# A change to a kernel

A Trainium2 kernel in raw Bass for eight cores. Each change is traced through the code before it is run; then its result is given, and at the end why.

## The inputs

From the reference program:

~~~python
D_MODEL = 1024
BATCH = 8
SEQ = 4096
DEPTH = 1
HEAD_DIM = 64
MIX_WIDTH = D_MODEL
ATT_WIDTH = MIX_WIDTH // 2
CONV_WIDTH = MIX_WIDTH - ATT_WIDTH
N_ATT_HEADS = ATT_WIDTH // HEAD_DIM
N_CONV_GROUPS = CONV_WIDTH // HEAD_DIM
N_GROUPS = N_ATT_HEADS + N_CONV_GROUPS
CONV_K = 3
D_FF = 256 * ((8 * D_MODEL // 3 + 255) // 256)
Q_BLOCK = 128
N_MOD = 9
EPS = 1e-6
IN_COLS = 3 * ATT_WIDTH + N_ATT_HEADS + 3 * CONV_WIDTH
def setup_inputs(seed: int = 0) -> dict:
    key = jax.random.key(seed)
    ks = jax.random.split(key, 20)
    f32 = jnp.float32
    D = D_MODEL
    def nrm(k, shape, fan_in):
        return jax.random.normal(k, shape, f32) * (fan_in ** -0.5)
    def gain(k, n):
        return 1.0 + 0.02 * jax.random.normal(k, (n,), f32)
    return {
        "x": jax.random.normal(ks[0], (BATCH, SEQ, D), f32),
        "c": jax.random.normal(ks[1], (BATCH, D), f32),
        "ada_w": nrm(ks[2], (D, N_MOD * D), D),
        "ada_b": 0.02 * jax.random.normal(ks[3], (N_MOD * D,), f32),
        "norm1_g": gain(ks[4], D),
        "ffn1_w_gate": nrm(ks[5], (D, D_FF), D),
        "ffn1_w_up": nrm(ks[6], (D, D_FF), D),
        "ffn1_w_down": nrm(ks[7], (D_FF, D), D_FF),
        "norm2_g": gain(ks[8], D),
        "w_in": nrm(ks[9], (D, IN_COLS), D),
        "forget_bias": 3.0 + 3.0 * jax.random.uniform(ks[10], (N_ATT_HEADS,), f32),
        "conv_w": nrm(ks[11], (CONV_K, CONV_WIDTH), CONV_K),
        "group_norm_g": gain(ks[12], MIX_WIDTH),
        "w_out": nrm(ks[13], (MIX_WIDTH, D), MIX_WIDTH),
        "norm3_g": gain(ks[14], D),
        "ffn2_w_gate": nrm(ks[15], (D, D_FF), D),
        "ffn2_w_up": nrm(ks[16], (D, D_FF), D),
        "ffn2_w_down": nrm(ks[17], (D_FF, D), D_FF),
        "final_g": gain(ks[18], D),
    }
~~~

## The kernel

This version passes the check below. Parts that the changes do not touch are left out, as marked.

~~~python
from contextlib import ExitStack
import numpy as np
import concourse.bass as bass
import concourse.mybir as mybir
from concourse.bass_utils import run_bass_kernel_spmd
F32 = mybir.dt.float32
BF16 = mybir.dt.bfloat16
AF = mybir.ActivationFunctionType
ALU = mybir.AluOpType
NB = 8
TB = 512
NFC = 22
EPS = 1e-6
# ... lines 14 to 27 left out
    def wait_ge(self, sem, n):
        if n > self.seen.get(id(sem), 0):
            self.e.wait_ge(sem, n)
            self.seen[id(sem)] = n
# ... lines 32 to 37 left out
        self.end = {}
# ... lines 39 to 44 left out
        before = self.until.get(b)
# ... lines 46 to 48 left out
        self.end[name] = len(self.end) + 1
    def tile(self, name):
        return self.banks[self.bank[name]]
WIDE = (0, 1, 2, 3, 4, 5, 6, 7)
FRING = (6, 7)
EARLY = 4
FRING4 = (2, 6, 3, 7)
def build_program():
# ... lines 57 to 82 left out
    hm_d = dscr("hms", [NB, 128, 8 * TB])
    with ExitStack() as st:
        base = [nc.sbuf_base + (-nc.sbuf_base) % 64]
        def at(name, off, shape, dt):
            return nc.alloc_sbuf_tensor_at(name, shape, dt, offset=off)
# ... lines 88 to 91 left out
        def sem(name):
            return st.enter_context(nc.semaphore(name))
# ... lines 94 to 96 left out
        KT = at("KT", o_arena, [128, 4, 8 * TB], BF16)
        Vc = at("Vc", o_arena + 32768, [128, 32, 4, 132], BF16)
        qT = at("qT", o_arena + 66560, [128, 4, TB], BF16)
        yT = at("yT", o_arena + 70656, [128, 8, TB], BF16)
# ... lines 101 to 111 left out
        actT = at("actT", o_act, [128, 12, TB], BF16)
        hF = at("hF", o_act + 12288, [128, 8, TB], BF16)
        gnr = at("gnr", o_act + 20480, [128, TB], F32)
        h7 = at("h7", o_act, [128, 8, TB], BF16)
# ... lines 116 to 118 left out
        pt = [at(f"pt{k}", o_pt + 1024 * k, [128, TB], BF16) for k in range(6)]
        sl = [at(f"sl{k}", o_pt + 3072 + 1024 * k, [128, TB], BF16) for k in range(3)]
        csb = at("csb", o_pt, [128, TB], F32)
        y1 = [at(f"y1{k}", o_pt + 2048 + 2048 * k, [128, TB], F32) for k in range(2)]
# ... lines 123 to 128 stand in the diff
        o_gsrc = room(8192)
        gsrc = [at(f"gsrc{k}", o_gsrc + 2048 * k, [128, TB], F32) for k in range(4)]
        ada_late = [at(f"ada_late{k}", o_gsrc + 4096 * k, [128, 1024], F32) for k in range(2)]
        rs = [at(f"rs{k}", room(2048), [128, TB], F32) for k in range(2)]
# ... lines 133 to 136 left out
        blk_b = at("blk_b", room(256), [128, 128], BF16)
# ... lines 138 to 140 left out
        vecs = at("vecs_s", room(240), [128, 60], F32)
# ... lines 142 to 158 left out
        assert base[0] <= nc.sbuf_usable_end, (base[0], nc.sbuf_usable_end)
# ... lines 160 to 166 left out
        d_vecs, d_ccol, d_adab = sem("d_vecs"), sem("d_ccol"), sem("d_adab")
        d_ada = [sem(f"d_ada{k}") for k in range(5)]
        d_adl = [sem(f"d_adl{k}") for k in range(2)]
        d_adg = [sem(f"d_adg{k}") for k in range(2)]
# ... lines 171 to 177 stand in the diff
        pe_done = sem("pe_done")
        p_const, p_ones = sem("p_const"), sem("p_ones")
        a_scol, a_sq, a_ln, a_rs = sem("a_scol"), sem("a_sq"), sem("a_ln"), sem("a_rs")
        a_h1, a_h2, a_h3 = sem("a_h1"), sem("a_h2"), sem("a_h3")
        a_silu, a_th, a_csb, a_bsb, a_y1 = sem("a_silu"), sem("a_th"), sem("a_csb"), sem("a_bsb"), sem("a_y1")
        a_gsq, a_gln, a_grs, a_q, a_v = sem("a_gsq"), sem("a_gln"), sem("a_grs"), sem("a_q"), sem("a_v")
        a_gcs, a_gcl, a_gcr = sem("a_gcs"), sem("a_gcl"), sem("a_gcr")
        a_ez, a_ez2, a_f, a_p = sem("a_ez"), sem("a_ez2"), sem("a_f"), sem("a_p")
        v_ada, v_modc, v_mods = sem("v_ada"), sem("v_modc"), sem("v_mods")
        v_nm1, v_nm2, v_nm3, v_fx = sem("v_nm1"), sem("v_nm2"), sem("v_nm3"), sem("v_fx")
# ... lines 188 to 194 stand in the diff
        unit1_no = {}
        unit1_end = {}
        closed = {}
        norm_no = {}
        def nkb_of(i):
            return 4 * i + 4
        def pair_steps(i):
            return [(pr, kb) for pr in range(4) for kb in range(nkb_of(i))]
        def step0(i):
            return sum(4 * nkb_of(j) for j in range(i))
        def norms_in_order():
            order = [("n1", 0), ("n1", 1), ("n1", 2)]
# ... lines 207 to 215 left out
        def ada_at(i, t):
            if i == 0:
                return range(32 + 16 * min(t, 11) // 11, 32 + 16 * min(t + 1, 11) // 11)
            if i == 1:
                return range(48 + 32 * t // NFC, 48 + 32 * (t + 1) // NFC)
            t += NFC * (i - 3)
            return range(80 + 64 * max(0, t) // 88, min(144, 80 + 64 * max(0, t + 1) // 88))
        def later(i, t, n):
            return (i + (t + n) // NFC, (t + n) % NFC)
        HALF_AT = {}
        LOAD_AT = {}
        for i_ in range(NB):
            for t_ in range(NFC):
                for k_ in ada_at(i_, t_):
                    if k_ % 8 == 7:
# ... lines 231 to 236 stand in the diff
            norm_no[name] = m
            sq_before[name] = 8 * m
        def tensor_program(e):
            pe = Eng(e)
            def open_group(name, sem, n, bank=None):
                before = G.take(name, G.next(WIDE) if bank is None else bank, sem, n)
                if before is not None:
                    pe.wait_ge(before[0], before[1])
                return G.tile(name)
            def close_group(mm, name):
                mm.then_inc(pe_done, 1)
                G.close(name)
# ... lines 249 to 253 left out
            def unit_used(name, group):
                unit_end[unit_no[name]] = G.end[group]
            def mod_half(n):
                v, hc = n // 2, n % 2
                pe.wait_ge(v_ada, 8 * n + 8)
                ps = open_group(("mod", v, hc), v_modc, n + 1)
                for f in range(4):
                    mm = e.matmul(ps[:, f:f + 1], mod_acc[n % 2][:, f * 128:(f + 1) * 128], ones_f[:, 0:1],
                                  start=True, stop=True)
                close_group(mm, ("mod", v, hc))
            def norm_stats(kind, i):
                m = norm_no[(kind, i)]
                ps = open_group((kind, i), a_ln, m + 1)
                for dc in range(8):
                    pe.wait_ge(a_sq, sq_before[(kind, i)] + dc + 1)
                    mm = e.matmul(ps[:], mean_b[:], sq[dc][:], start=(dc == 0), stop=(dc == 7))
                close_group(mm, (kind, i))
            def ffn1(i):
                for h, (f0, nf) in enumerate(FH):
                    for fc in range(f0, f0 + nf):
                        n = NFC * i + fc
                        for kind, W, sem in (("g1", W1g, a_silu), ("u1", W1u, v_act)):
                            if i == 0 and fc % 2 == 0:
                                pe.wait_ge(d_w1[fc + (kind == "u1")], 16)
                            ps = open_group((kind, i, fc), sem, n + 1)
                            for kc in range(8):
                                pe.wait_ge(a_h1, 8 * i + kc + 1)
                                mm = e.matmul(ps[:], W[:, fc, kc, :], hT[:, kc, :], start=(kc == 0), stop=(kc == 7))
# ... lines 282 to 286 left out
                        if fc == 20:
                            norm_stats("n1", i + 1)
                    for dc in range(8):
                        m = 16 * i + 8 * h + dc
                        ps = open_group(("d1", i, h, dc), v_dn1, m + 1)
# ... lines 292 to 294 left out
                            pe.wait_ge(d_ws1[dc], 16 * (2 * i + h - 1))
                        dv = wd1[m % NSLOT1][:, 0:nf * 128].rearrange("p (j d) -> p j d", j=nf)
                        for j in range(nf):
# ... lines 298 to 308 stand in the diff
                    pe.wait_ge(d_hml, 16 * i)
                v0v = unit(("in", i, 4))[:, 0:2048].rearrange("p (k f) -> p k f", k=8)
                v1v = unit(("in", i, 5))[:, 0:2112].rearrange("p (k f) -> p k f", k=8)
                for tt in range(4):
                    n = 4 * i + tt
                    for what, wv, nw, sem in (("v0", v0v, 256, a_v), ("v1", v1v, 264, v_v)):
                        ps = open_group((what, i, tt), sem, n + 1)
                        for kc in range(8):
                            if i == 0:
                                pe.wait_ge(a_h1, 8 * NB + kc + 1)
                            mm = e.matmul(ps[:, 0:nw], hT[:, kc, tt * 128:(tt + 1) * 128], wv[:, kc, :],
                                          start=(kc == 0), stop=(kc == 7))
# ... lines 321 to 323 left out
                for u in range(4):
                    wname = ("in", i, u)
                    wv = unit(wname)[:, 0:2048].rearrange("p (k f) -> p k f", k=8)
                    for s_ in range(2):
                        j = 2 * (u % 2) + s_
                        ps = open_group(("qk", i, u, s_), a_q if u < 2 else v_k, 4 * i + j + 1)
                        for kc in range(8):
                            mm = e.matmul(ps[:], wv[:, kc, s_ * 128:(s_ + 1) * 128], hT[:, kc, :],
# ... lines 332 to 339 left out
                    if u == 2:
# ... lines 341 to 343 left out
                        mm = e.matmul(ps[:, 32:64], ones_f[:], sp_[:].rearrange("p a h -> p (a h)"),
                                      start=True, stop=True)
                        close_group(mm, ("cum", i))
                for cc in range(4):
                    for what, u0, sem in (("C", 8, a_csb), ("X", 10, v_u), ("B", 6, a_bsb)):
                        wname = ("in", i, u0 + cc // 2)
                        wv = unit(wname)[:, 0:2048].rearrange("p (k f) -> p k f", k=8)
                        ps = open_group((what, i, cc), sem, 4 * i + cc + 1)
                        for kc in range(8):
                            mm = e.matmul(ps[:], wv[:, kc, (cc % 2) * 128:(cc % 2 + 1) * 128], hT[:, kc, :],
# ... lines 354 to 356 left out
            def ffn2(i, rings):
                for h, (f0, nf) in enumerate(FH):
                    for j in range(nf):
                        fc = f0 + j
                        n = NFC * i + fc
                        for kind, sem in (("g2", v_sg), ("u2", v_act2)):
                            wname = (kind, i, fc // 2)
                            wv = unit(wname)[:, 0:2048].rearrange("p (k f) -> p k f", k=8)
                            ps = open_group((kind, i, fc), sem, n + 1, G.next(rings[-1]))
                            for kc in range(8):
                                pe.wait_ge(a_h3, 8 * i + kc + 1)
                                mm = e.matmul(ps[:], wv[:, kc, (fc % 2) * 128:(fc % 2 + 1) * 128], hF[:, kc, :],
# ... lines 369 to 372 left out
                                yield (kind, i, fc) if kc == 7 else None
                    for dc in range(8):
                        wname = ("d2", i, h, dc)
                        dv = unit(wname)[:, 0:nf * 128].rearrange("p (j d) -> p j d", j=nf)
                        ps = open_group(("d2", i, h, dc), v_dn2, 16 * i + 8 * h + dc + 1, G.next(rings[-1]))
                        for j in range(nf):
                            pe.wait_ge(v_act2, NFC * i + f0 + j + 1)
                            mm = e.matmul(ps[:], dv[:, j, :], actT[:, j, :], start=(j == 0), stop=(j == nf - 1))
                            if j == nf - 1:
                                close_group(mm, ("d2", i, h, dc))
                                unit_used(wname, ("d2", i, h, dc))
                            yield ("d2", i, h, dc) if j == nf - 1 else None
# ... lines 385 to 391 stand in the diff
                    while done[0] < upto:
                        name = next(fgen)
                        done[0] += 1
                        if name is not None:
                            closed.setdefault(key, []).append(name)
                def qk(s):
                    pr, kb = steps[s]
                    dq = kb - 4 * i
# ... lines 400 to 406 stand in the diff
                        ps = open_group(("s", i, s, half), a_p, 2 * (step0(i) + s) + half + 1, 2 * t + half)
                        both.append(ps)
                    for half in range(2):
                        b0 = 64 * half
                        mm = e.matmul(both[half][:, n0:TB], KT[b0:b0 + 64, pr, kb * 128:(kb + 1) * 128],
                                      qT[b0:b0 + 64, pr, n0:TB], start=True, stop=(dq < 0))
                        if dq < 0:
                            close_group(mm, ("s", i, s, half))
                    if dq >= 0:
                        for half in range(2):
                            mm = e.matmul(both[half][:, n0:n0 + 128], ident_b[:], mask_b[:], start=False, stop=True)
                            close_group(mm, ("s", i, s, half))
                def pv(s):
                    pr, kb = steps[s]
                    n0 = max(0, kb - 4 * i) * 128
                    for half in range(2):
                        k = 2 * (step0(i) + s) + half
                        if kb == 0:
                            open_group(("po", i, pr, half), v_po, 8 * i + 2 * pr + half + 1, 4 + half)
                        po = G.tile(("po", i, pr, half))
# ... lines 427 to 430 left out
                        c0 = 2 * half
                        mm = e.matmul(po[:, n0:TB], Vc[:, kb, pr, c0:c0 + 128], pt[(2 * s + half) % 6][:, n0:TB],
                                      start=(kb == 0), stop=(kb == nkb - 1))
# ... lines 434 to 466 stand in the diff
                gn_att(3)
                if i > 0:
                    fill(total + TAIL, (i, last))
# ... lines 470 to 485 stand in the diff
            norm_stats("n1", 0)
            for n in range(4):
                mod_half(n)
# ... lines 489 to 494 left out
            for n, name in enumerate(rest):
# ... lines 496 to 505 left out
        def scalar_program(e):
            act = Eng(e)
            def group(name):
                act.wait_ge(pe_done, G.end[name])
                return G.tile(name)
            def square(kind, i, dc):
                name = (kind, i)
# ... lines 513 to 526 stand in the diff
                if m > 0:
                    act.wait_ge(pe_done, G.end[NORMS[m - 1]])
                e.activation(sq[dc][:], xb[i % 2][:, dc, :], AF.Square).then_inc(a_sq, 1)
            def rstd(kind, i):
                m = norm_no[(kind, i)]
                r = rs[0] if kind in ("n1", "n3") else rs[1]
                ps = group((kind, i))
                if kind == "n1":
                    act.wait_ge(v_nm1, 8 * i)
                elif kind == "n2":
                    act.wait_ge(v_nm2, 8 * (i - 1))
                elif kind == "n3":
                    act.wait_ge(v_nm1, 8 * NB + 8)
                    act.wait_ge(v_nm3, 8 * i)
                else:
                    act.wait_ge(v_nm2, 8 * (NB - 1))
                    act.wait_ge(v_fx, 8 * i)
                e.activation(r[:], ps[:], AF.Ln, bias=EPS, scale=1.0).then_inc(a_ln, 1)
                act.wait_ge(a_ln, m + 1)
                e.activation(r[:], r[:], AF.Exp, scale=-0.5).then_inc(a_rs, 1)
            def h1(i):
                if i > 0:
                    act.wait_ge(pe_done, G.end[("u1", i - 1, NFC - 1)])
                for dc in range(8):
                    act.wait_ge(v_nm1, 8 * i + dc + 1)
                    c0 = dc if i < NB else 24 + dc
                    e.activation(hT[:, dc, :], nt[dc % 2][:], AF.Identity, bias=modc[:, c0:c0 + 1],
                                 scale=1.0).then_inc(a_h1, 1)
            def h2(i, dc):
                n = 8 * (i - 1) + dc
                act.wait_ge(v_nm2, n + 1)
                if i < NB - 1:
                    dst = sq[dc][:]
                else:
# ... lines 561 to 570 stand in the diff
                    act.wait_ge(d_hm7, 16)
                e.activation(hF[:, dc, :], nt[dc % 2][:], AF.Identity, bias=modc[:, 48 + dc:49 + dc],
                             scale=1.0).then_inc(a_h3, 1)
            def load_rows(i, t):
# ... lines 575 to 577 left out
            def ffn1(i):
                for fc in range(NFC):
                    n = NFC * i + fc
                    ps = group(("g1", i, fc))
# ... lines 582 to 585 left out
                        square("n2", i - 1, 2 * fc - 2)
                        square("n2", i - 1, 2 * fc - 1)
                    if i > 1 and fc == 6:
                        rstd("n2", i - 1)
# ... lines 590 to 627 stand in the diff
                kind, j = ("n2", NB - 1) if i == 0 else ("n3", i - 1)
                def norm_h(dc):
                    if i == 0:
                        h2(j, dc)
# ... lines 632 to 636 left out
                for tt in range(4):
                    n = 4 * i + tt
                    ps = group(("v0", i, tt))
# ... lines 640 to 643 left out
                e.activation(ez[:], ez[:], AF.Exp, scale=-1.0).then_inc(a_ez, 1)
                act.wait_ge(a_ez, i + 1)
                e.activation(ez[:], ez[:], AF.Ln, bias=1.0, scale=1.0).then_inc(a_ez2, 1)
# ... lines 647 to 653 left out
                for cc in range(4):
# ... lines 655 to 658 left out
                    if cc == 0:
                        act.wait_ge(v_g, 8 * i + 8)
                        act.wait_ge(v_po, 8 * i)
                        e.activation(fsc[:], fval[:], AF.Exp, scale=-0.5).then_inc(a_f, 1)
                    ps = group(("B", i, cc))
                    act.wait_ge(v_yT, 12 * i)
                    e.copy(gsrc[cc][:], ps[:]).then_inc(a_bsb, 1)
                    act.wait_ge(v_u, m + 1)
                    e.activation(y1[cc % 2][:], ubuf[cc % 2][:, 2:TB + 2], AF.Identity,
                                 scale=vecs[:, 48 + cc:49 + cc]).then_inc(a_y1, 1)
            def tanh(name):
                _, i, fc = name
                n = NFC * i + fc
                ps = group(name)
                act.wait_ge(v_sg, n - 1)
                e.activation(th[n % 2][:], ps[:], AF.Tanh, scale=0.5).then_inc(a_th, 1)
            def tanhs(key):
                for name in closed.get(key, ()):
# ... lines 677 to 687 stand in the diff
                steps = pair_steps(i)
                nkb = nkb_of(i)
                act.wait_ge(v_bias, i + 1)
                for s, (pr, kb) in enumerate(steps):
                    n0 = max(0, kb - 4 * i) * 128
                    if s == 0:
                        act.wait_ge(v_u, 4 * i + 4)
                    elif s <= 2:
                        act.wait_ge(v_cv, 4 * i + 2 + s)
                    for half in range(2):
                        k = 2 * (step0(i) + s) + half
                        h = 2 * pr + half
# ... lines 700 to 724 stand in the diff
                        square("nf", i - 1, dc)
                    rstd("nf", i - 1)
                for dc in range(8):
# ... lines 728 to 731 left out
            for dc in range(8):
                square("n1", 0, dc)
            rstd("n1", 0)
# ... lines 735 to 754 left out
        def vector_program(e):
            dve = Eng(e)
            def group(name):
                dve.wait_ge(pe_done, G.end[name])
                return G.tile(name)
            def ada_row(k):
                n, kc, p = k // 8, k % 8, k // 2
# ... lines 762 to 771 left out
                if kc == 0:
                    if n >= 2:
                        dve.wait_ge(pe_done, G.end[("mod", (n - 2) // 2, n % 2)])
                    e.tensor_scalar(acc[:], aw, scol[:, kc:kc + 1], None, ALU.mult).then_inc(v_ada, 1)
                else:
                    dve.wait_ge(v_ada, k)
                    e.scalar_tensor_tensor(acc[:], aw, scol[:, kc:kc + 1], acc[:],
                                           ALU.mult, ALU.add).then_inc(v_ada, 1)
            def mod_half(n):
                v, hc = n // 2, n % 2
# ... lines 782 to 799 left out
            def mod_derive(l):
                e.scalar_tensor_tensor(acol[:, l * 8:(l + 1) * 8], modc[:, (3 * l + 1) * 8:(3 * l + 2) * 8], 1.0,
                                       vecs[:, l * 8:(l + 1) * 8], ALU.add, ALU.mult).then_inc(v_mods, 1)
            def mod_gate(l):
                e.tensor_scalar(gcol[:, l * 8:(l + 1) * 8], modc[:, (3 * l + 2) * 8:(3 * l + 3) * 8],
                                (0.5, 1.0, 0.25)[l], None, ALU.mult).then_inc(v_mods, 1)
            def nm(kind, i, dc):
                m = norm_no[(kind, i)]
                if kind == "n1":
                    l, r, sem, h, n = (0 if i < NB else 1), rs[0], v_nm1, a_h1, 8 * i + dc
                elif kind == "n2":
                    l, r, sem, h, n = 1, rs[1], v_nm2, a_h2, 8 * (i - 1) + dc
                else:
                    l, r, sem, h, n = 2, rs[0], v_nm3, a_h3, 8 * i + dc
# ... lines 814 to 816 left out
                e.scalar_tensor_tensor(nt[dc % 2][:], xb[i % 2][:, dc, :], acol[:, l * 8 + dc:l * 8 + dc + 1],
                                       r[:], ALU.mult, ALU.mult).then_inc(sem, 1)
            def nt_free(kind, i):
                if kind == "n1":
                    dve.wait_ge(a_h1, 8 * i + 8)
                elif kind == "n2":
                    dve.wait_ge(a_h2, 8 * i)
# ... lines 824 to 830 left out
            def ffn1(i):
                for h, (f0, nf) in enumerate(FH):
                    if h == 1:
                        dve.wait_ge(pe_done, G.end[("d1", i, 0, 7)])
                    elif i > 0:
                        dve.wait_ge(pe_done, G.end[("d1", i - 1, 1, 7)])
                    for fc in range(f0, f0 + nf):
# ... lines 838 to 840 left out
                        e.tensor_tensor(actT[:, fc - f0, :], ps[:], sl[n % 3][:], ALU.mult).then_inc(v_act, 1)
# ... lines 842 to 848 left out
                    if h == 1:
                        if i > 1:
                            nt_free("n2", i - 1)
                        else:
                            nt_free("n1", i)
                        for dc in range(8):
                            nm("n1", i + 1, dc)
                    dve.wait_ge(v_mods, 2)
                    for dc in range(8):
                        ps = group(("d1", i, h, dc))
                        if h == 1:
# ... lines 860 to 869 stand in the diff
                e.scalar_tensor_tensor(xb[i % 2][:, dc, :], xb[i % 2][:, dc, :], vecs[:, 24 + dc:25 + dc],
                                       rs[1][:], ALU.mult, ALU.mult).then_inc(v_fx, 1)
            def in_proj(i):
                for tt in range(4):
                    n = 4 * i + tt
                    ps = group(("v1", i, tt))
                    e.tensor_tensor(fz[:, tt, :], ps[:, 256:264], vecs[:, 52:60], ALU.add).then_inc(v_f, 1)
# ... lines 877 to 879 left out
                dve.wait_ge(v_f, 4 * i + 4)
                e.tensor_scalar(sp_[:], fz[:], -1.0, 0.0, ALU.mult, ALU.max).then_inc(v_z, 1)
                e.scalar_tensor_tensor(ez[:], fz[:], -1.0, fz[:], ALU.mult, ALU.max).then_inc(v_z, 1)
# ... lines 883 to 891 left out
                if i > 0:
                    dve.wait_ge(v_mods, 5)
                    dve.wait_ge(v_yT, 12 * i)
# ... lines 895 to 912 left out
                nkb = nkb_of(i)
                e.scalar_tensor_tensor(biasT[:, 0:nkb, :], mid2[:, None, :].broadcast_to([128, nkb, 8]), -0.5,
                                       Gall[:, 0:nkb, :], ALU.mult, ALU.add).then_inc(v_bias, 1)
                e.tensor_tensor(fval[:], fval[:], mid2[:, None, :].broadcast_to([128, 4, 8]),
                                ALU.subtract).then_inc(v_g, 1)
                for u in range(2, 4):
                    for s_ in range(2):
                        j = 2 * (u % 2) + s_
                        ps = group(("qk", i, u, s_))
                        e.tensor_copy(KT[:, j, i * TB:(i + 1) * TB], ps[:]).then_inc(v_k, 1)
                for cc in range(4):
# ... lines 924 to 930 left out
                    e.tensor_tensor(u[:, 2:TB + 2], ps[:], csb[:], ALU.mult).then_inc(v_u, 1)
# ... lines 932 to 935 left out
                    e.scalar_tensor_tensor(y[:], u[:, 1:TB + 1], vecs[:, 44 + cc:45 + cc], y[:],
                                           ALU.mult, ALU.add).then_inc(v_c1, 1)
                    e.tensor_copy(hist[:, cc, :], u[:, TB:TB + 2]).then_inc(v_hist, 1)
                    dve.wait_ge(v_c1, m + 1)
                    e.scalar_tensor_tensor(y[:], u[:, 0:TB], vecs[:, 40 + cc:41 + cc], y[:],
                                           ALU.mult, ALU.add).then_inc(v_c2, 1)
# ... lines 942 to 944 left out
                    e.tensor_tensor(b[:], b[:], y[:], ALU.mult).then_inc(v_cv, 1)
            def ffn2_part(key):
                for name in closed.get(key, ()):
                    i = name[1]
                    ps = group(name)
                    if name[0] == "g2":
                        n = NFC * i + name[2]
                        dve.wait_ge(a_th, n + 1)
                        e.scalar_tensor_tensor(sg2[n % 2][:], th[n % 2][:], 1.0, ps[:],
                                               ALU.add, ALU.mult).then_inc(v_sg, 1)
                    elif name[0] == "u2":
# ... lines 956 to 958 left out
                        if name[2] == 12:
                            dve.wait_ge(pe_done, G.end[("d2", i, 0, 7)])
                        e.tensor_tensor(actT[:, name[2] - f0, :], ps[:], sg2[n % 2][:],
                                        ALU.mult).then_inc(v_act2, 1)
                    else:
                        _, i, h, dc = name
                        dve.wait_ge(v_mods, 6)
                        if h == 1:
                            dve.wait_ge(v_dn2, 16 * i + dc + 1)
                        e.scalar_tensor_tensor(xb[i % 2][:, dc, :], ps[:], gcol[:, 16 + dc:17 + dc],
# ... lines 969 to 976 stand in the diff
                    ps = group(("po", i, pr, half))
                    e.tensor_tensor(osb[half][0:np_, :].rearrange("p (a t) -> p a t", a=4),
# ... lines 979 to 984 stand in the diff
                for half in range(2):
                    b0 = 64 * half
                    e.scalar_tensor_tensor(yT[b0:b0 + 64, pr, :], osb[half][b0:b0 + 64, :],
                                           vecs[b0:b0 + 64, 32 + pr:33 + pr], gnr[b0:b0 + 64, :],
                                           ALU.mult, ALU.mult).then_inc(v_yT, 1)
            def attention(i):
                steps = pair_steps(i)
                nkb = nkb_of(i)
# ... lines 993 to 1010 stand in the diff
                    dve.wait_ge(d_x1l[i % 2], 16 * ((i + 1) // 2))
                for dc in range(8):
                    ps = group(("out", i, dc))
                    e.scalar_tensor_tensor(xb[i % 2][:, dc, :], ps[:], gcol[:, 8 + dc:9 + dc],
                                           xb[i % 2][:, dc, :], ALU.mult, ALU.add).then_inc(v_out, 1)
# ... lines 1016 to 1038 left out
            dve.wait_ge(v_yT, 12 * NB)
# ... lines 1040 to 1050 left out
        def sync_program(e):
# ... lines 1052 to 1055 left out
            def load_d1(i, h):
                nf = FH[h][1]
                for dc in range(8):
                    m = 16 * i + 8 * h + dc
                    sp.wait_ge(pe_done, G.end[("d1", (m - 8) // 16, (m - 8) // 8 % 2, dc)])
# ... lines 1061 to 1069 left out
            def load(name, src, ncol, source):
                n = unit_no[name]
                if n >= NSLOT:
                    sp.wait_ge(pe_done, unit_end[n - NSLOT])
# ... lines 1074 to 1128 left out
        def gpsimd_program(e):
            gp = Eng(e)
            count = [0]
            def const(op):
                op.then_inc(p_const, 1)
                count[0] += 1
                gp.wait_ge(p_const, count[0])
            def load_w1(u):
                src = w1g_d if u % 2 == 0 else w1u_d
                W = W1g if u % 2 == 0 else W1u
# ... lines 1139 to 1165 left out
            def cast_d1(h):
                nf = FH[h][1]
                for dc in range(8):
                    if h == 1:
                        gp.wait_ge(pe_done, G.end[("d1", 0, 0, dc)])
                        gp.wait_ge(d_s1s[dc], 16)
                    elif dc >= 5:
                        gp.wait_ge(v_ada, 32)
                    e.dma_start(out=wd1[dc][:, 0:nf * 128],
                                in_=w1d_d[h * 8 + dc][:, 0:nf * 128]).then_inc(d_wc1[dc], 16)
            def conv(name, out_ap, in_ap):
                c = conv_no[name] = len(conv_no)
                if c >= 8:
                    gp.wait_ge(d_conv[c % 8], 16 * (c // 8))
# ... lines 1180 to 1182 left out
            for h, (f0, nf) in enumerate(FH):
# ... lines 1184 to 1187 left out
            gp.wait_ge(v_ada, 28)
            for u in range(12):
                load_w1(u)
            cast_d1(0)
# ... lines 1192 to 1208 stand in the diff
            def load_x1(i):
                if i == 1:
                    gp.wait_ge(d_x1s[1], 16 * (NB // 2))
                    gp.wait_ge(v_nm2, 8 * (NB - 1))
                else:
                    gp.wait_ge(d_out[i % 2], 16 * (i // 2))
                e.dma_start(out=xb[i % 2][:].rearrange("p a t -> p (a t)"), in_=x1_d[i]).then_inc(d_x1l[i % 2], 16)
            def store_out(i):
                gp.wait_ge(v_fx, 8 * i + 8)
                e.dma_start(out=out_d[i], in_=xb[i % 2][:].rearrange("p a t -> p (a t)")).then_inc(d_out[i % 2], 16)
            gp.wait_ge(a_h2, 8 * (NB - 1))
            e.dma_start(out=hm_d[NB - 1], in_=h7[:].rearrange("p a t -> p (a t)")).then_inc(d_hm7, 16)
# ... lines 1221 to 1228 left out
            for dc in range(8):
                gp.wait_ge(v_fx, 8 * (NB - 1) + dc + 1)
                e.dma_start(out=out_d[NB - 1][:, dc * TB:(dc + 1) * TB], in_=xb[(NB - 1) % 2][:, dc, :]).then_inc(d_out[1], 16)
            gp.wait_ge(d_out[0], 16 * (NB // 2))
            gp.wait_ge(d_out[1], 16 * (NB // 2 - 1 + 8))
# ... lines 1234 to 1250 left out
        for dc in range(8):
# ... lines 1252 to 1254 left out
def kernel(x, c, ada_w, ada_b, norm1_g, ffn1_w_gate, ffn1_w_up, ffn1_w_down,
# ... lines 1256 to 1260 left out
    vecs = np.zeros((128, 60), np.float32)
# ... lines 1262 to 1295 left out
~~~

## The check

Each version is built for the chip and then run in the instruction-level simulator with its race detector on. The run must end, and the outputs must be finite and agree with the reference within bounds. A version can fail by a data race, a semaphore race, a deadlock, NaN or inf, wrong values, a read of memory that it has not written, or a refusal by the build. The simulator fills memory that was never written with NaN and refuses most reads of bytes that still belong to an earlier tile. The race detector takes semaphore waits and drains, with what follows from them, as order. Queue order serves between TensorE's matmuls and transposes, except in the row-tile case below; on another engine it does not order a compute instruction's write after an earlier compute instruction's read, whatever the distance. It also counts as data races, when nothing orders them, two engines on one PSUM bank and 32-partition quadrant, reads included; two matmuls from different row tiles of one tiling mode into one bank and quadrant; and two Pool instructions in which different Q7 cores both read or both write the same 16 partitions, the cores being counted from each operand's start partition. A wait on an engine's compute instruction covers its earlier compute instructions. Most reads of SBUF or PSUM bytes last written under another tensor's name are refused, padding included.

## Change 1, to the kernel above

~~~diff
--- before.py
+++ after.py
@@ -123,6 +123,7 @@
         o_osb = room(4096)
         osb = [at(f"osb{k}", o_osb + 2048 * k, [128, TB], F32) for k in range(2)]
         o_sq = room(4096)
+        sq4 = [at(f"sq4{k}", (o_sq, o_osb)[k], [128, 4 * TB], BF16) for k in range(2)]
         sq = [at(f"sq{k}", (o_sq if k < 4 else o_osb) + 1024 * (k % 4), [128, TB], BF16) for k in range(8)]
         nt = [at(f"nt{k}", room(2048), [128, TB], F32) for k in range(2)]
         osq = [at(f"osq{k}", o_sq + 1024 * k, [128, TB], BF16) for k in range(2)]
@@ -171,7 +172,7 @@
         d_x = [sem(f"d_x{k}") for k in range(2)]
         d_x1s = [sem(f"d_x1s{k}") for k in range(2)]
         d_x1l = [sem(f"d_x1l{k}") for k in range(2)]
-        d_hms = [sem(f"d_hms{k}") for k in range(8)]
+        d_hms = [sem(f"d_hms{k}") for k in range(2)]
         d_hm7 = sem("d_hm7")
         d_hml = sem("d_hml")
         d_out = [sem(f"d_out{k}") for k in range(2)]
@@ -188,7 +189,7 @@
         v_act, v_dn1, v_sg, v_act2, v_dn2 = sem("v_act"), sem("v_dn1"), sem("v_sg"), sem("v_act2"), sem("v_dn2")
         v_u, v_c1, v_c2, v_hist, v_cv = sem("v_u"), sem("v_c1"), sem("v_c2"), sem("v_hist"), sem("v_cv")
         v_yT, v_k, v_z, v_v, v_cum, v_g = sem("v_yT"), sem("v_k"), sem("v_z"), sem("v_v"), sem("v_cum"), sem("v_g")
-        v_bias, v_po, v_out, v_f = sem("v_bias"), sem("v_po"), sem("v_out"), sem("v_f")
+        v_bias, v_po, v_out, v_f, v_gsq = sem("v_bias"), sem("v_po"), sem("v_out"), sem("v_f"), sem("v_gsq")
         G = Banks(pbanks)
         unit_no = {}
         unit_end = {}
@@ -231,6 +232,9 @@
                         HALF_AT[later(i_, t_, 2 if i_ > 0 else 1)] = k_ // 8
                     if k_ % 2 == 1 and 24 <= k_ // 2 + 2 < 72:
                         LOAD_AT.setdefault(later(i_, t_, 1), []).append(k_ // 2 + 2)
+        KORDER = (0, 4, 1, 5, 2, 6, 7, 3)
+        YT_AT = [2, 5, 8, 11, 3, 6, 9, 12]
+        NLATE = 6
         NORMS = norms_in_order()
         sq_before = {}
         for m, name in enumerate(NORMS):
@@ -298,11 +302,6 @@
                             pe.wait_ge(v_act, NFC * i + f0 + j + 1)
                             mm = e.matmul(ps[:], dv[:, j, :], actT[:, j, :], start=(j == 0), stop=(j == nf - 1))
                         close_group(mm, ("d1", i, h, dc))
-            def gn_conv(i, n):
-                pe.wait_ge(a_gcs, 4 * i + n + 1)
-                ps = open_group(("gc", i, n), a_gcl, 4 * i + n + 1, n % 2 if i <= EARLY else 2 * (n % 2))
-                mm = e.matmul(ps[:], blk_b[:], sq[n % 2][:], start=True, stop=True)
-                close_group(mm, ("gc", i, n))
             tile_no = [0]
             def in_proj(i):
                 if i > 0:
@@ -385,7 +384,7 @@
             def attention(i):
                 steps = pair_steps(i)
                 nkb = nkb_of(i)
-                rings = [FRING4 if i <= EARLY else FRING]
+                rings = [FRING4 if 1 <= i <= EARLY else FRING]
                 fgen = ffn2(i - 1, rings) if i > 0 else iter(())
                 done = [0]
                 def fill(upto, key):
@@ -400,7 +399,7 @@
                     n0 = max(0, dq) * 128
                     pe.wait_ge(a_q, 4 * i + pr + 1)
                     pe.wait_ge(v_k, 4 * (kb // 4) + pr + 1)
-                    t = tile_no[0] % 2 if i > EARLY else 0
+                    t = 0 if 1 <= i <= EARLY else tile_no[0] % 2
                     tile_no[0] += 1
                     both = []
                     for half in range(2):
@@ -434,33 +433,34 @@
                         if kb == nkb - 1:
                             close_group(mm, ("po", i, pr, half))
                 def gn_att(pr):
-                    pe.wait_ge(a_gsq, 8 * i + 2 * pr + 2)
-                    t = tile_no[0] % 2 if i > EARLY else 0
+                    if i == 0:
+                        pe.wait_ge(v_gsq, 2 * pr + 2)
+                    else:
+                        pe.wait_ge(a_gsq, 8 * (i - 1) + 2 * pr + 2)
+                    t = 0 if 1 <= i <= EARLY else tile_no[0] % 2
                     tile_no[0] += 1
                     ps = open_group(("ga", i, pr), a_gln, 4 * i + pr + 1, 2 * t)
                     e.matmul(ps[:], wa_b[0:65, :], osq[0][0:65, :], start=True, stop=False)
                     mm = e.matmul(ps[:], wb_b[:], osq[1][:], start=False, stop=True)
                     close_group(mm, ("ga", i, pr))
+                    pe.wait_ge(a_gcs, 4 * i + pr + 1)
+                    ps = open_group(("gc", i, pr), a_gcl, 4 * i + pr + 1, 2 * t + 1)
+                    mm = e.matmul(ps[:], blk_b[:], sq[2][:], start=True, stop=True)
+                    close_group(mm, ("gc", i, pr))
                 total = 528 - TAIL if i > 0 else 0
                 if i == NB - 1:
                     total = 528 - TAIL - REST
                 qk(0)
                 for s in range(len(steps)):
-                    if s + 1 < len(steps) and i > EARLY:
+                    if s + 1 < len(steps) and not 1 <= i <= EARLY:
                         qk(s + 1)
                     fill(total * (2 * s + 1) // (2 * len(steps)), (i, s))
-                    if s + 1 < len(steps) and i <= EARLY:
+                    if s + 1 < len(steps) and 1 <= i <= EARLY:
                         qk(s + 1)
                     pv(s)
                     fill(total * (2 * s + 2) // (2 * len(steps)), (i, s))
                     if s >= nkb and s % nkb == 2:
                         gn_att(s // nkb - 1)
-                    if s == 3 or (s == 5 and i > 0):
-                        gn_conv(i, s - 3)
-                        gn_conv(i, s - 2)
-                        if i == 0:
-                            gn_conv(i, 2)
-                            gn_conv(i, 3)
                 last = len(steps)
                 if i > 0:
                     fill(total + TAIL // 2, (i, last))
@@ -470,16 +470,25 @@
                 rings.append(WIDE)
                 return fgen
             def out_proj(i):
-                for dc in range(8):
+                def part(dc, n0, n1):
                     wname = ("o", i, dc // 2)
                     wv = unit(wname)[:, 0:2048].rearrange("p (k f) -> p k f", k=8)
-                    ps = open_group(("out", i, dc), v_out, 8 * i + dc + 1)
-                    for n_, kc in enumerate((4, 5, 6, 7, 0, 1, 2, 3)):
-                        pe.wait_ge(v_yT, 12 * i + (kc - 3 if kc >= 4 else 4 + 2 * kc + 2))
+                    if n0 == 0:
+                        open_group(("out", i, dc), v_out, 8 * i + dc + 1)
+                    ps = G.tile(("out", i, dc))
+                    for n_ in range(n0, n1):
+                        kc = KORDER[n_]
+                        pe.wait_ge(v_yT, 12 * i + YT_AT[kc])
                         mm = e.matmul(ps[:], wv[:, kc, (dc % 2) * 128:(dc % 2 + 1) * 128], yT[:, kc, :],
                                       start=(n_ == 0), stop=(n_ == 7))
-                    close_group(mm, ("out", i, dc))
-                    unit_used(wname, ("out", i, dc))
+                    if n1 == 8:
+                        close_group(mm, ("out", i, dc))
+                        unit_used(wname, ("out", i, dc))
+                for dc in range(8):
+                    if dc == 0:
+                        for d in range(4):
+                            part(d, 0, NLATE)
+                    part(dc, NLATE if dc < 4 else 0, 8)
                     if dc == 2 and 0 < i < NB - 1:
                         norm_stats("nf", i - 1)
             pe.wait_ge(p_const, N_CONST)
@@ -513,14 +522,14 @@
                 if kind == "n1":
                     act.wait_ge(d_x[i % 2], 16 * (i // 2 + 1))
                     if i >= 3:
-                        act.wait_ge(d_hms[dc], 16 * (i - 2))
+                        act.wait_ge(d_hms[dc // 4], 16 * (i - 2))
                 elif kind == "n2":
                     act.wait_ge(v_dn1, 16 * i + 8 + dc + 1)
                 elif kind == "n3":
-                    act.wait_ge(pe_done, G.end[("ga", i, 3)])
+                    act.wait_ge(pe_done, G.end[("gc", i, 3)])
                     act.wait_ge(v_out, 8 * i + dc + 1)
                 else:
-                    act.wait_ge(pe_done, G.end[("ga", min(i + 1, NB - 1), 3)])
+                    act.wait_ge(pe_done, G.end[("gc", min(i + 1, NB - 1), 3)])
                     act.wait_ge(v_yT, 12 * min(i + 2, NB))
                     act.wait_ge(v_dn2, 16 * i + 8 + dc + 1)
                 m = norm_no[name]
@@ -561,10 +570,6 @@
                     dst = h7[:, dc, :]
                 e.activation(dst, nt[dc % 2][:], AF.Identity, bias=modc[:, 24 + dc:25 + dc],
                              scale=1.0).then_inc(a_h2, 1)
-            def store_h2(i, dc):
-                n = 8 * (i - 1) + dc
-                act.wait_ge(a_h2, n + 1)
-                e.dma_start(out=hm_d[i][:, dc * TB:(dc + 1) * TB], in_=sq[dc][:]).then_inc(d_hms[dc], 16)
             def h3(i, dc):
                 act.wait_ge(v_nm3, 8 * i + dc + 1)
                 if i == 0 and dc == 0:
@@ -590,38 +595,35 @@
                     if i > 1 and 7 <= fc <= 10:
                         h2(i - 1, 2 * fc - 14)
                         h2(i - 1, 2 * fc - 13)
-                    if i > 1 and 8 <= fc <= 11:
-                        store_h2(i - 1, 2 * fc - 16)
-                        store_h2(i - 1, 2 * fc - 15)
                     if 16 <= fc <= 19:
                         square("n1", i + 1, 2 * fc - 32)
                         square("n1", i + 1, 2 * fc - 31)
                 rstd("n1", i + 1)
                 h1(i + 1)
-            gcr = [nt[0], nt[1], rs[0], rs[1]]
             def gc_square(i, n):
                 act.wait_ge(v_cv, 4 * i + n + 1)
-                if n >= 2:
-                    act.wait_ge(pe_done, G.end[("gc", i, n - 2)])
-                e.activation(sq[n % 2][:], gsrc[n][:], AF.Square).then_inc(a_gcs, 1)
-            def gc_rstd(i, n0):
-                if i == 0:
-                    act.wait_ge(v_nm1, 8 * NB + 8)
+                if n > 0:
+                    act.wait_ge(pe_done, G.end[("gc", i, n - 1)])
+                e.activation(sq[2][:], gsrc[n][:], AF.Square).then_inc(a_gcs, 1)
+            def gc_ln(i, n):
+                if n == 0 and i == 0:
                     act.wait_ge(v_nm2, 8 * (NB - 1))
-                else:
+                elif n == 0:
                     act.wait_ge(v_nm3, 8 * i)
-                    act.wait_ge(v_fx, 8 * max(0, i - 1))
-                for n in range(n0, n0 + 2):
-                    ps = group(("gc", i, n))
-                    e.activation(gcr[n][:], ps[:], AF.Ln, bias=EPS, scale=1.0).then_inc(a_gcl, 1)
-                for n in range(n0, n0 + 2):
-                    act.wait_ge(a_gcl, 4 * i + n + 1)
-                    e.activation(gcr[n][:], gcr[n][:], AF.Exp, scale=-0.5).then_inc(a_gcr, 1)
+                elif n >= 2:
+                    act.wait_ge(v_yT, 12 * i + 3 * n - 3)
+                ps = group(("gc", i, n))
+                e.activation(nt[n % 2][:], ps[:], AF.Ln, bias=EPS, scale=1.0).then_inc(a_gcl, 1)
+            def gc_exp(i, n):
+                act.wait_ge(a_gcl, 4 * i + n + 1)
+                e.activation(nt[n % 2][:], nt[n % 2][:], AF.Exp, scale=-0.5).then_inc(a_gcr, 1)
             def gn_ln(i, pr):
                 k = 4 * i + pr
                 ps = group(("ga", i, pr))
-                act.wait_ge(v_yT, 12 * i + (4 + 2 * pr if pr > 0 else 0))
+                act.wait_ge(v_yT, 12 * i + 3 * pr)
                 e.activation(gnr[:], ps[:], AF.Ln, bias=0.0, scale=1.0).then_inc(a_gln, 1)
+            def gn_exp(i, pr):
+                k = 4 * i + pr
                 act.wait_ge(a_gln, k + 1)
                 e.activation(gnr[:], gnr[:], AF.Exp, scale=-0.5).then_inc(a_grs, 1)
             def in_proj(i):
@@ -677,11 +679,11 @@
                     if name[0] == "g2":
                         tanh(name)
             def ga_square(i, pr):
+                if i == 0:
+                    return
                 act.wait_ge(v_po, 8 * i + 2 * pr + 2)
                 if pr > 0:
                     act.wait_ge(pe_done, G.end[("ga", i, pr - 1)])
-                else:
-                    act.wait_ge(pe_done, G.end[("gc", i, 3)])
                 e.activation(osq[0][0:65, :], osb[0][0:65, :], AF.Square).then_inc(a_gsq, 1)
                 e.activation(osq[1][:], osb[1][:], AF.Square).then_inc(a_gsq, 1)
             def attention(i):
@@ -700,25 +702,25 @@
                         ps = group(("s", i, s, half))
                         e.activation(pt[(2 * s + half) % 6][:, n0:TB], ps[:, n0:TB], AF.Exp, bias=biasT[:, kb, h:h + 1],
                                      scale=0.125).then_inc(a_p, 1)
-                    if s == 2:
-                        gc_square(i, 0)
-                        gc_square(i, 1)
-                    if s == 4:
-                        gc_rstd(i, 0)
-                        gc_square(i, 2)
-                        gc_square(i, 3)
-                    if s == (4 if i == 0 else 6):
-                        gc_rstd(i, 2)
                     if s >= nkb and s % nkb == 1:
                         ga_square(i, s // nkb - 1)
+                        gc_square(i, s // nkb - 1)
                     if s >= nkb and s % nkb == 3:
                         gn_ln(i, s // nkb - 1)
+                        gc_ln(i, s // nkb - 1)
+                    if s >= nkb and s % nkb == (3 if i == 0 else 4):
+                        gn_exp(i, s // nkb - 1)
+                        gc_exp(i, s // nkb - 1)
                     if s > 0:
                         tanhs((i, s - 1))
                 tanhs((i, len(steps) - 1))
+                gc_square(i, 3)
                 ga_square(i, 3)
                 tanhs((i, len(steps)))
                 gn_ln(i, 3)
+                gn_exp(i, 3)
+                gc_ln(i, 3)
+                gc_exp(i, 3)
             def out_proj(i):
                 if 0 < i < NB - 1:
                     for dc in range(8):
@@ -860,10 +862,9 @@
                             dve.wait_ge(v_dn1, 16 * i + dc + 1)
                         e.scalar_tensor_tensor(xb[i % 2][:, dc, :], ps[:], gcol[:, dc:dc + 1], xb[i % 2][:, dc, :],
                                                ALU.mult, ALU.add).then_inc(v_dn1, 1)
-            gcr = [nt[0], nt[1], rs[0], rs[1]]
             def gc_scale(i, n):
                 dve.wait_ge(a_gcr, 4 * i + n + 1)
-                e.scalar_tensor_tensor(yT[:, 4 + n, :], gsrc[n][:], vecs[:, 36 + n:37 + n], gcr[n][:],
+                e.scalar_tensor_tensor(yT[:, 4 + n, :], gsrc[n][:], vecs[:, 36 + n:37 + n], nt[n % 2][:],
                                        ALU.mult, ALU.mult).then_inc(v_yT, 1)
             def final_scale(i, dc):
                 dve.wait_ge(a_rs, norm_no[("nf", i)] + 1)
@@ -969,8 +970,11 @@
                                                xb[i % 2][:, dc, :], ALU.mult, ALU.add).then_inc(v_dn2, 1)
             def po_copy(i, pr):
                 if pr > 0:
-                    dve.wait_ge(a_gsq, 8 * i + 2 * pr)
-                    dve.wait_ge(v_yT, 12 * i + 4 + 2 * pr)
+                    if i == 0:
+                        dve.wait_ge(v_gsq, 2 * pr)
+                    else:
+                        dve.wait_ge(a_gsq, 8 * (i - 1) + 2 * pr)
+                    dve.wait_ge(v_yT, 12 * i + 3 * pr)
                 dve.wait_ge(a_f, i + 1)
                 for half, np_ in ((0, 65), (1, 128)):
                     h = 2 * pr + half
@@ -979,6 +983,13 @@
                                     ps[0:np_, :].rearrange("p (a t) -> p a t", a=4),
                                     fsc[0:np_, :, h][:, :, None].broadcast_to([np_, 4, 128]),
                                     ALU.mult).then_inc(v_po, 1)
+            def ga_square0(pr):
+                if pr > 0:
+                    dve.wait_ge(pe_done, G.end[("ga", 0, pr - 1)])
+                for half, np_ in ((0, 65), (1, 128)):
+                    dve.wait_ge(v_po, 2 * pr + half + 1)
+                    e.tensor_tensor(osq[half][0:np_, :], osb[half][0:np_, :], osb[half][0:np_, :],
+                                    ALU.mult).then_inc(v_gsq, 1)
             def ga_scale(i, pr):
                 dve.wait_ge(a_grs, 4 * i + pr + 1)
                 dve.wait_ge(v_po, 8 * i + 2 * pr + 2)
@@ -993,18 +1004,18 @@
                 for s in range(len(steps)):
                     if s >= nkb and s % nkb == 0:
                         po_copy(i, s // nkb - 1)
+                        if i == 0:
+                            ga_square0(s // nkb - 1)
                     ffn2_part((i, s))
-                    if s == 4 or (s == 6 and i > 0):
-                        gc_scale(i, s - 4)
-                        gc_scale(i, s - 3)
-                        if i == 0:
-                            gc_scale(i, 2)
-                            gc_scale(i, 3)
-                    if s >= nkb and s % nkb == 3:
+                    if s >= nkb and s % nkb == (3 if i == 0 else 4):
                         ga_scale(i, s // nkb - 1)
+                        gc_scale(i, s // nkb - 1)
                 po_copy(i, 3)
+                if i == 0:
+                    ga_square0(3)
                 ffn2_part((i, len(steps)))
                 ga_scale(i, 3)
+                gc_scale(i, 3)
             def out_proj(i):
                 dve.wait_ge(v_mods, 4)
                 if i > 0:
@@ -1192,17 +1203,26 @@
             for u in range(12, 22):
                 load_w1(u)
             cast_d1(1)
+            def store_h2(i, hc):
+                gp.wait_ge(a_h2, 8 * (i - 1) + 4 * hc + 4)
+                e.dma_start(out=hm_d[i][:, 4 * hc * TB:4 * (hc + 1) * TB], in_=sq4[hc][:]).then_inc(d_hms[hc], 16)
+            stored = 1
             for c, (name, out_ap, in_ap) in enumerate(todo):
                 t = 2 * NFC + 128 * c // len(todo)
+                while stored < NB - 1 and t >= NFC * (stored + 1) + 9:
+                    store_h2(stored, 0)
+                    store_h2(stored, 1)
+                    stored += 1
                 gp.wait_ge(pe_done, G.end[("u1", t // NFC, t % NFC)])
                 conv(name, out_ap, in_ap)
+            assert stored == NB - 1
             gp.wait_ge(pe_done, G.end[("u1", NB - 1, NFC - 1)])
             e.memset(Vc[:, :, :, 64:66], 1.0).then_inc(p_ones, 1)
             def load_h(i):
                 gp.wait_ge(pe_done, G.end[("B", i - 1, 3)])
                 if i < NB - 1:
-                    for dc in range(8):
-                        gp.wait_ge(d_hms[dc], 16 * i)
+                    for hc in range(2):
+                        gp.wait_ge(d_hms[hc], 16 * i)
                 else:
                     gp.wait_ge(d_hm7, 16)
                 e.dma_start(out=hT[:].rearrange("p a t -> p (a t)"), in_=hm_d[i]).then_inc(d_hml, 16)
~~~

### Trace

1. Hunks in order.
 - Allocation: new `sq4[0]` at `o_sq` and `sq4[1]` at `o_osb`, each [128, 2048] bf16 (4096 bytes), over the bytes of `sq[0..3]` and `sq[4..7]`. No room is added.
 - `d_hms` shrinks from 8 semaphores to 2; `v_gsq` is added.
 - New `KORDER`, `YT_AT`, `NLATE`.
 - TensorE: `gn_conv` goes, its matmul moves into `gn_att` on bank `2 * t + 1`; tile 0 now alternates score banks; `out_proj` is split into parts.
 - ScalarE: norm squares wait on `gc` and `d_hms[dc // 4]`; `store_h2` is removed; `gc_square`, `gc_ln`, `gc_exp` run once per pair through `sq[2]` and `nt`; `gn_exp` is split off; `ga_square` is skipped for tile 0.
 - VectorE: `gc_scale` reads `nt`; `po_copy` waits on new counts; `ga_square0` is new.
 - Pool: `store_h2` appears, reading `sq4[hc]`, and `load_h` waits on two semaphores.

2. `YT_AT` counts. VectorE issues `ga_scale(i, pr)` (two increments of `v_yT`), then `gc_scale(i, pr)` (one), so each pair adds 3. Attention chunk kc is finished at 3kc+2: 2, 5, 8, 11. Conv chunk 4+n is finished at 3n+3: 3, 6, 9, 12. The table [2, 5, 8, 11, 3, 6, 9, 12] agrees. `KORDER` names each of 0..7 once; with n_=0 starting and n_=7 stopping, each `out` group has eight matmuls.

3. Split of `out_proj`. Does any group lose its start or get opened twice? For dc 0..3, `part(d, 0, 6)` opens, and `part(dc, 6, 8)` finds n0=6 and only takes `G.tile`. For dc 4..7, `part(dc, 0, 8)` does both. Four groups stand open at once on distinct `WIDE` entries, hence four banks, so one group's start flag cannot clear another's bits. The first six chunks need `v_yT` up to 12i+9, which follows from pair 2 and does not depend on `out`. No cycle.

4. Score and norm banks. For i=0, t alternates, giving banks 0,1 or 2,3, with `po` on 4,5; there is no FFN fill. For i=1..4, t=0 uses banks 0,1 and the fill uses 2,6,3,7. For i above 4, t alternates and the fill uses 6,7. `ga` takes bank 2t and `gc` takes 2t+1, each through `open_group` with its evacuation count (`a_gln`, `a_gcl` at 4i+pr+1). These close with their waits.

5. Conv norm chain. `gc_square(i, n)` waits for `gc` n-1 before rewriting `sq[2]`; `gn_att` waits `a_gcs` 4i+pr+1. `gc_ln` for n=2 waits `v_yT` 12i+3, which is exactly `gc_scale(i, 0)`'s increment, so `nt[0]` has been read; n=3 waits 12i+6, which covers `nt[1]`. `gc_ln(0, 0)` waits `v_nm2` 56 and, through `group(("gc", 0, 0))`, on a matmul that waited for a later ScalarE instruction than the `h2` reads of `nt`. The old use of `rs` is gone, so the removed `v_fx` wait guards nothing here.

6. `ga_square0`. VectorE multiplies `osb` by itself into `osq`, waiting for its own `v_po` 2pr+half+1. Both inputs start at partition 0, in SBUF. TensorE waits `v_gsq` 2pr+2. Before pair pr+1 overwrites `osb`, `po_copy` waits `v_gsq` 2(pr+1) and `v_yT` 3(pr+1). With pr=1 these are 2 and 3, the full counts of pair 0. For later tiles `a_gsq` is offset by 8(i-1); tile 0 adds nothing to it, so tile 1 starts at 0 and needs 2, 4, 6, 8. The counts hold.

7. Tile-to-tile reuse of `osq`. `ga_square(i, 0)` lost its wait on `gc` 3. Could it write while `ga(i-1, 3)` is being read? ScalarE's own `gn_ln(i-1, 3)` had waited for that group on `pe_done`. Ordered.

8. Pool `store_h2` timing. The loop runs `t = 44 + 128c // len(todo)`. Store 1 is issued once t reaches 22·2+9=53, store 3 at 97, store 6 at 163; t ends near 171 for a long `todo`, so the assert `stored == NB - 1` can be met. Does it deadlock? Store i waits `a_h2` 8(i-1)+8, which ScalarE produces in `ffn1(i+1)` at fc 7..10. The squares of `n1` that wait `d_hms` 16(i'-2) run at fc 16..19 with i'=i+2, needing 16i. Earlier conversions wait only for `u1` groups at smaller t, as far as printed. No cycle shows. The full conversion list is left out.

9. Semaphore counts of the store. Each half increments its own `d_hms[hc]` by 16 per tile, and the full multiple is waited for in `square` and `load_h`. Two stores on one semaphore could be mixed only if both were in flight; the ScalarE squares of the following `n1` wait for the earlier one before a later `h2` can run, so that is excluded.

10. Who writes the bytes the store reads, and under what name? The producer is unchanged: in `h2`, for `i < NB - 1`, `dst = sq[dc][:]`, with ScalarE writing `e.activation(dst, ...)`. So for tile 1 the 1024-byte pieces at `o_sq + 1024 * k` are written as `sq0` to `sq3`, and those at `o_osb + 1024 * k` as `sq4` to `sq7` of the old list. The consumer now is `in_=sq4[hc][:]`, a separate `at(...)` tensor over the same range (`sq40` or `sq41`). No printed line writes through `sq4`: it appears only in its allocation and in this read. The removed store read `sq[dc][:]`, the very tensor that `h2` wrote.

11. Is that only a matter of bookkeeping? The addresses agree: piece dc sits at byte 1024·(dc % 4) of its half, just where columns (dc % 4)·512 of `sq4[hc]` lie, so the values on a chip would be right, and `a_h2` orders the accesses. The check, however, refuses most reads of SBUF or PSUM bytes last written under another tensor's name. All 4096 bytes of `sq4[0]` were last written as `sq0..sq3`. The first store, `store_h2(1, 0)`, meets this as soon as `a_h2` reaches 4, in the second half of `ffn1(2)`, before any attention. Other overlays that can be followed in print (`h7`, `osq`, `nt`) are written under the name that reads them.

12. Weighing. Every count, bank and buffer followed above closes, and no race or cycle was found in the printed lines. One access does not close: Pool's DMA from `sq4[hc]`, whose bytes carry the names of `sq`. It runs on every schedule and comes early, ahead of all the attention changes. The forecast is a refused read of memory holding another tensor's data.

Verdict before the run: it reads memory that it has not written, or goes out of bounds (chance of passing: 4 in 100).

### Result

The version read memory that it had not written, or went out of bounds.

~~~text
RuntimeError: Attempt to read data for sbuf tensor sq40_96 (id: 59) accessed memory that's potentially conflicting with
  - sq0_98 (line 87, 
~~~

## Trying a fix

Step 10 found this fault. The refused read under `sq40` is Pool's `in_=sq4[hc][:]` with hc 0, and the named conflict `sq0` is the tensor through which `h2` wrote piece 0. The repair must let `h2` write through `sq4`, which keeps one store for each half.

~~~diff
--- before.py
+++ after.py
@@ -566,5 +566,5 @@
                 act.wait_ge(v_nm2, n + 1)
                 if i < NB - 1:
-                    dst = sq[dc][:]
+                    dst = sq4[dc // 4][:, (dc % 4) * TB:(dc % 4 + 1) * TB]
                 else:
                     dst = h7[:, dc, :]
~~~

The four pieces of each half fill columns 0 to 2047 of `sq4[hc]` before `a_h2` releases its store, so the read meets only its own name. Addresses, counts and space stay as they were. The next norm squares write `sq` again before TensorE reads it. The remaining risk is a second fault, in the Pool order among left-out conversions or in the new attention norms, none of which the failed run is known to have reached. Chance of passing: 83 in 100.

The patched version passed the check.

The run confirms that the refusal is gone and that nothing behind it failed; it was not made on a chip. The patch only quiets the check: same bytes, same order, nothing given up.

"The repair must let `h2` write through `sq4`": reading each `sq[dc]` would also match names, at four transfers per half. "none of which the failed run is known to have reached": `sq40` is read only after conversions with t below 53.

## Why change 1 failed

The deciding rule is stated in the check: "Most reads of SBUF or PSUM bytes last written under another tensor's name are refused, padding included". Before the change the removed `store_h2` read `in_=sq[dc][:]`, the very tensor that `h2` wrote, so writer and reader shared a name.

By the code only the checker objects: the addresses coincide, and the wait for `8 * (i - 1) + 4 * hc + 4` covers all four writes of the half. A chip run of the failing version: not run.

The trace in hindsight. The forecast was right. Step 10 decided it.

Step 11 is false in "in the second half of `ffn1(2)`". The calls `h2(i - 1, 2 * fc - 14)` and `h2(i - 1, 2 * fc - 13)` bring `a_h2` to 4 at fc 8 of 22. Its "as soon as" also omits Pool's condition t >= 22·2+9 = 53. It also lists `nt` among the overlays, though the printed allocation gives `nt` its own `room(2048)`.

Step 6 changes the meaning of pr in "With pr=1 these are 2 and 3". The counts are right for `po_copy(0, 1)`, but in its formulas 2(pr+1) and 3(pr+1) that call is pr=0.

Step 8 is false in "Earlier conversions wait only for `u1` groups at smaller t, as far as printed". The printed `conv` also waits for `d_conv[c % 8]` from its ninth call on; that is a wait for an earlier conversion and closes no cycle.

Steps 3, 4 and 8 lean on the left-out bank allocator or the conversion list. The patched version keeps the attention and `out_proj` changes and the two half-stores, so the simulator's doubts there are settled; the chip's are not.

To carry over. When a change reads bytes through a second tensor laid over them, as here to merge several transfers, check under which tensor's name the bytes were last written: if it is another's, this check refuses most such reads even when addresses and waits are right.
